# A change to a kernel

A Trainium2 kernel in raw Bass. Each change is traced through the code before it is run; then its result is given, and at the end why.

## The inputs

From the reference program:

~~~python
D_MODEL = 1024
BATCH = 1
SEQ = 512
DEPTH = 2
N_MIXERS = 4
HEAD_DIM = 64
ROPE_THETA = 500000.0
ROT_DIM = HEAD_DIM // 4
Q_BLOCK = 128
A_HEADS = 16
A_KV_HEADS = 4
A_WINDOW = 128
B_HEADS = 16
B_Q_RANK = 384
B_KV_RANK = 256
B_NOPE = 64
B_ROPE = 32
B_V = 64
C_HEADS = 16
C_KV_HEADS = 4
C_CMP_LEN = 32
C_CMP_STRIDE = 16
C_CMP_HIDDEN = 128
C_SEL_LEN = 64
C_N_SEL = 16
C_WINDOW = 512
D_HEADS = 8
D_SUB = 64
M_GROUPS = 4
M_PER_GROUP = 8
M_EXPERTS = M_GROUPS * M_PER_GROUP
M_TOPK = 2
M_HIDDEN = 512
LN_EPS = 1e-5
RMS_EPS = 1e-6
D_MIX = D_MODEL
N_GROUPS = 4
GROUP_WIDTH = D_MIX // N_GROUPS
N_HEADS_GROUP = GROUP_WIDTH // HEAD_DIM
CONF_KERNEL = 31
SHORT_KERNEL = 3
FFN_KERNEL = 3
D_FF = 2816
BLOCK_Q = 128
RET_CHUNK = 128
ROPE_BASE = 10000.0
NORM_EPS = 1e-6
N_IN_SLICES = 12
D_IN = N_IN_SLICES * GROUP_WIDTH
_drawn_inputs = setup_inputs
def setup_inputs(seed=0):
    out = dict(first_inputs(seed))
    for name, value in second_inputs(seed + 1).items():
        if name != "x":
            out[name + "_2"] = value
    return out
def setup_inputs(seed=0):
    import zlib
    import numpy as np
    out = dict(_drawn_inputs(seed))
    spreads = {}
    factors = {'b_q_norm': 7.01, 'b_kv_norm': 3.987, 'conf_dw_b_2': 2.848, 'conf_ln_b_2': 5.999}
    for name, (base, spread) in spreads.items():
        noise = np.random.default_rng([zlib.crc32(name.encode()), seed]).standard_normal(out[name].shape)
        drawn = base * np.exp(spread * noise) if base else spread * noise
        out[name] = jnp.asarray(drawn.astype(out[name].dtype))
    for name, factor in factors.items():
        out[name] = (out[name] * factor).astype(out[name].dtype)
    return out
~~~

## The kernel

This version passes the check below. Parts that the changes do not touch are left out, as marked.

~~~python
import math
from contextlib import ExitStack
import numpy as np
import concourse.bass as bass
from concourse import mybir
F32, BF16, I32, U32 = mybir.dt.float32, mybir.dt.bfloat16, mybir.dt.int32, mybir.dt.uint32
F32R = mybir.dt.float32r
ALU = mybir.AluOpType
ACT = mybir.ActivationFunctionType
AX = mybir.AxisListType
P = 128
SEQ = 512
D = 1024
NT = SEQ // P
ND = D // P
HD = 64
# ... lines 17 to 21 left out
B_HEADS, B_QR, B_KVR, B_NOPE, B_ROPE, B_V = 16, 384, 256, 64, 32, 64
# ... lines 23 to 32 left out
N_SLICES = 12
# ... lines 34 to 39 left out
SB_HEADS = RET_HEADS = 4
C_ID, C_ONE, C_TRISB, C_TRIRANK, C_BLK, C_RA, C_RB, C_RR = range(0, 1024, 128)
# ... lines 42 to 123 left out
class Core:
    def __init__(self, nc, a, out):
        self.nc, self.a, self.out, self.stale = nc, a, out, []
        self.resid = nc.alloc_sbuf_tensor("resid", [P, NT, D], F32)
        self.cst = nc.alloc_sbuf_tensor("cst", [P, C_END], F32)
        self.identb = nc.alloc_sbuf_tensor("identb", [P, P], BF16)
        self.maskab = nc.alloc_sbuf_tensor("maskab", [P, 2 * P], BF16)
        self.masksb = nc.alloc_sbuf_tensor("masksb", [P, P], BF16)
        self.rankb = nc.alloc_sbuf_tensor("rankb", [P, 2, P], BF16)
        self.ps = nc.alloc_psum_tensor("ps", [P, 8, 512], F32)
# ... lines 134 to 143 left out
    def const(self, at, n=P):
        return self.cst[:, at:at + n]
# ... lines 146 to 148 left out
def rope_tile(k, dve, link, raw, rot, tables, tmp, rotated):
    link(dve.tensor_tensor(tmp[:, 0, :], raw, tables[:, 0, :], ALU.mult))
    dve.wait_ge(*rotated)
    link(dve.tensor_tensor(tmp[:, 1, :], rot, tables[:, 1, :], ALU.mult))
# ... lines 153 to 159 left out
class Plan:
    def __init__(self, k, name, at):
        self.nc, self.name, self.at = k.nc, name, at
    def put(self, name, kb, shape, dt=F32):
        end = int(kb * 1024) + math.prod(shape[1:]) * (2 if dt == BF16 else 4)
        assert int(kb * 1024) % 32 == 0 and self.at + end <= self.nc.sbuf_usable_end, (name, self.at + end)
        return self.nc.alloc_sbuf_tensor_at(f"{self.name}_{name}", shape, dt, offset=self.at + int(kb * 1024))
    def split(self, name, hi_kb, lo_kb, shape):
        return self.put(name + "_hi", hi_kb, shape, F32R), self.put(name + "_lo", lo_kb, shape, F32R)
    def row(self, kb, tensors):
        out, at = [], int(kb * 1024)
# ... lines 171 to 300 left out
class AfterMix:
# ... lines 302 to 310 left out
    def add(self, k, dve, t, half, bank):
        n = 2 * t + half
        part = k.resid[:, t, half * 512:(half + 1) * 512]
# ... lines 314 to 321 left out
        for half in range(2):
# ... lines 323 to 353 left out
def window_layer(k, base, layer, r, weights):
    st = Stage(k.nc, "win")
    plan = Plan(k, "win", base)
# ... lines 357 to 363 left out
    bare, tmp, tables = plan.put("bare", 164, [P, 2, SEQ]), plan.put("tmp", 168, [P, 2, SEQ]), plan.put("tables", 172, [P, 2, SEQ])
# ... lines 365 to 373 left out
    K, V, Q, O = 0, 1, 2, 6
# ... lines 375 to 388 left out
    with k.nc.Block() as block:
        @block.sync
        def _(sp):
            def load(p):
# ... lines 393 to 398 left out
                elif p < O:
                    gp, half = (p - Q) // 2, (p - Q) % 2
                    for g in range(2):
                        at = HD * (8 * gp + 4 * g + 2 * half)
# ... lines 403 to 448 left out
        def _(pe):
# ... lines 450 to 481 left out
            def scores(u):
                n, gp, half = units[u]
                w = width(n)
                pe.wait_ge(placed, tile_of(u, 1) + 3)
                if u >= 7:
                    pe.wait_ge(expd, u - 1)
                elif u and u < 6:
                    pe.wait_ge(expd, u)
                for g in range(2):
                    pe.matmul(k.ps[:, pair(u) + g, :].rearrange("p (i c) -> p i c", i=2)[:, :, 0:w], k.identb[:, :],
                              k.maskab[:, 2 * P - w:2 * P].unsqueeze(1).to_broadcast([P, 2, w]), start=True, stop=False)
                for i in range(2):
                    for g in range(2):
                        rows = slice(HD * g, HD * g + HD)
                        ins = pe.matmul(k.ps[:, pair(u) + g, i * 256:i * 256 + w], qT[rows, tile_of(u, i), cols(n)], kT[rows, gp, (n + 1) * P - w:(n + 1) * P],
                                        start=False, stop=i == 1)
                ins.then_inc(scored, 1)
# ... lines 499 to 509 left out
            def mix(u):
                n, gp, half = units[u]
                nk = width(n) // P
                pe.wait_ge(turned_kept, u + 1)
                if u:
                    pe.wait_ge(o_lo, u)
                for kt in range(nk):
                    for g in range(2):
                        at = HD * (2 * gp + g)
                        ins = pe.matmul(k.ps[HD * g:HD * g + HD, 6, 0:2 * P], v[:, n + kt - nk + 1, at:at + HD], probsT[:, kt, 2 * P * g:2 * P * g + 2 * P],
                                        start=kt == 0, stop=kt == nk - 1)
                ins.then_inc(mixed, 1)
# ... lines 522 to 627 left out
        def _(act):
# ... lines 629 to 631 left out
            def high(p):
                free = {3: 2, 4: 6, 5: 8, 6: 10, 7: 12, 8: 14, 9: 14}
                if p in free:
                    act.wait_ge(proj, free[p])
                act.wait_ge(loaded[p % 2], loads_of(p))
                act.activation(laid(p, pieces[p][0][:, :]), as_read(p), ACT.Copy).then_inc(hi_made, 1)
# ... lines 638 to 644 left out
            def exps(u):
# ... lines 646 to 651 left out
                for h in range(4):
                    ins = act.activation(probs[:, b, h, 0:w], heads(u)[:, h, 0:w], ACT.Exp, bias=nm[:, b, h:h + 1],
                                         scale=HD ** -0.5, accum_out=sm[:, b, h:h + 1])
# ... lines 655 to 739 left out
            def low(p):
                dve.wait_ge(hi_made, p + 1)
                hi, lo = pieces[p]
                dve.tensor_tensor(laid(p, lo[:, :]), as_read(p), laid(p, hi[:, :].bitcast(F32)), ALU.subtract).then_inc(lo_made, 1)
# ... lines 744 to 848 left out
class Routes:
    def __init__(self, nc, name):
        self.weight = nc.alloc_sbuf_tensor(f"{name}_weight", [P, TOPK, NT], F32)
        self.take = nc.alloc_sbuf_tensor(f"{name}_take", [P, COLS], I32)
        self.put = nc.alloc_sbuf_tensor(f"{name}_put", [P, COLS], I32)
# ... lines 854 to 867 left out
    def load(self, sp, layer, s, e, before, chunks=range(6)):
# ... lines 869 to 898 left out
    take, put = st.sb("take", [SLOTS, 1], I32), st.sb("put", [P, 1], I32)
# ... lines 900 to 1076 left out
def latent_layer(k, base, layer, before, r, weights):
    st = Stage(k.nc, "lat")
    plan = Plan(k, "lat", base)
# ... lines 1080 to 1087 left out
    bare, tmp, tables = plan.put("bare", 24, [P, 2, SEQ]), plan.put("tmp", 28, [P, 2, SEQ]), plan.put("tables", 44, [P, 2, SEQ])
# ... lines 1089 to 1100 left out
     up, bare_kept, rotated, placed, kr_made, q_kept, k_kept, v_kept, scored, maxed, expd, normed, turned, turned_kept, mixed, o_hi, o_lo, chain) = (
# ... lines 1102 to 1107 left out
    DOWN, UQ, UKV, O = 0, 3, 6, 8
# ... lines 1109 to 1118 left out
    scale = (B_NOPE + B_ROPE) ** -0.5
# ... lines 1120 to 1144 left out
    with k.nc.Block() as block:
        @block.sync
        def _(sp):
            def load(p):
# ... lines 1149 to 1151 left out
                if p < UQ:
                    src = a["b_w_down"][0, :, cuts[p]:cuts[p + 1]].rearrange("(j p) c -> p j c", p=P)
                    dst = dst.rearrange("p (j c) -> p j c", j=ND)
                elif p < UKV:
                    src = a["b_w_uq"][0, (p - UQ) * P:(p - UQ + 1) * P, :]
                elif p < O:
                    src = a["b_w_ukv"][0, (p - UKV) * P:(p - UKV + 1) * P, :]
                else:
                    src = a["b_w_o"][0, (p - O) * 2 * P:(p - O + 1) * 2 * P, :].rearrange("(j p) c -> p j c", p=P)
# ... lines 1161 to 1210 left out
        def _(pe):
# ... lines 1212 to 1216 left out
            def down_tile(m, part):
# ... lines 1218 to 1220 left out
                at = m * P - cuts[p]
# ... lines 1222 to 1229 left out
            def up_unit(i):
# ... lines 1231 to 1233 left out
                if kind in ("qr", "qn"):
# ... lines 1235 to 1237 left out
                    at = D + m * P if kind == "qr" else m * P
# ... lines 1239 to 1257 left out
            def scores(u):
                n, g = units[u]
                w = (n + 1) * P
                if u == 0:
                    pe.wait_ge(placed, 4)
                    pe.wait_ge(kr_made, 4)
                    pe.wait_ge(q_kept, 8)
                    pe.wait_ge(k_kept, 8)
                    pe.wait_ge(v_kept, 2)
                else:
                    pe.wait_ge(expd, u)
                for i in range(4):
                    rows_ = slice(64 * (i % 2), 64 * (i % 2) + 64)
                    pe.matmul(k.ps[:, i, 0:w], qT[rows_, 2 * g + i // 2, cols(n)], kT[rows_, 2 * g + i // 2, 0:w], start=True, stop=False)
                for i in range(4):
                    rows_ = slice(32 * i, 32 * i + 32)
                    pe.matmul(k.ps[:, i, 0:w], qr[rows_, g, cols(n)], kr[rows_, 0:w], start=False, stop=False)
                for i in range(4):
                    ins = pe.matmul(k.ps[:, i, cols(n)], k.identb[:, :], k.maskab[:, P:2 * P], start=False, stop=True)
                ins.then_inc(scored, 1)
            def turn(u, second):
                n, g = units[u]
                done = turns_to(u) + second
# ... lines 1281 to 1287 left out
            def mix(u):
                n, g = units[u]
                pe.wait_ge(turned_kept, turns_to(u + 1))
                pe.wait_ge(v_kept, 2 * (n + 1))
                if u:
                    pe.wait_ge(o_lo, u)
                for pair in range(2):
                    for kt in range(n + 1):
                        for half in range(2):
                            i = 2 * pair + half
                            at = B_V * (4 * g + i)
                            ins = pe.matmul(k.ps[64 * half:64 * half + 64, 6, pair * P:(pair + 1) * P], v[:, kt, at:at + B_V], probsT[:, kt, i * P:(i + 1) * P],
                                            start=kt == 0, stop=kt == n)
                ins.then_inc(mixed, 1)
# ... lines 1302 to 1381 left out
        def _(act):
# ... lines 1383 to 1385 left out
            def high(p):
                if p in (UQ, UQ + 1, UQ + 2):
                    act.wait_ge(weighed, NT)
                elif p == UKV:
                    act.wait_ge(down, 6)
                elif p in (O, O + 1):
                    act.wait_ge(kr_made, 4)
                    act.wait_ge(up, UP[("qn", 7)] + 1)
                elif p >= O + 2:
                    act.wait_ge(up, len(kinds))
                act.wait_ge(loaded[p % 2], 16 * (p // 2 + 1))
                src = raw[:, p % 2, 0:size(p)]
                if split(p):
                    for dst, one in zip(stores(p, 0), parts(p, src)):
                        act.activation(dst, one, ACT.Copy).then_inc(hi_made, 1)
                else:
                    act.activation(whole(p, 0), src, ACT.Copy).then_inc(hi_made, 1)
# ... lines 1403 to 1421 left out
            def keep_up(i):
                kind, m = kinds[i]
                act.wait_ge(up, i + 1)
                src = k.ps[:, up_bank(i), :]
# ... lines 1426 to 1523 left out
        def _(dve):
# ... lines 1525 to 1535 left out
            def low(p):
                dve.wait_ge(hi_made, done_of(p))
                src = raw[:, p % 2, 0:size(p)]
                if split(p):
                    for lo, hi, one in zip(stores(p, 1), stores(p, 0), parts(p, src)):
                        dve.tensor_tensor(lo, one, hi.bitcast(F32), ALU.subtract).then_inc(lo_made, 1)
                else:
                    dve.tensor_tensor(whole(p, 1), src, whole(p, 0).bitcast(F32), ALU.subtract).then_inc(lo_made, 1)
# ... lines 1544 to 1578 left out
            def out_low(u):
                n, g = units[u]
                dve.wait_ge(o_hi, u + 1)
                at = o[1][:, 2 * g:2 * g + 2, cols(n % 2)], o[0][:, 2 * g:2 * g + 2, cols(n % 2)].bitcast(F32)
# ... lines 1583 to 1643 left out
GATE, CONV, SBQ, SBK, SBV, RQ, RK, RV, RG, SCC, SCH, SCB = range(N_SLICES)
UNITS = [(s, i) for s in range(N_SLICES) for i in range(NT if s in (SBV, RV) else 2)]
UNIT = {x: u for u, x in enumerate(UNITS)}
DONE = [UNIT[(s, NT - 1 if s in (SBV, RV) else 1)] + 1 for s in range(N_SLICES)]
OUT_ORDER = (1, 0, 2, 3)
AT_OUT, AT_UP, AT_DOWN = N_SLICES, N_SLICES + OUT_CHUNKS, N_SLICES + OUT_CHUNKS + 2 * STEPS
PIECES = AT_DOWN + STEPS
WHOLE = STEPS - TOKEN_WISE
# ... lines 1652 to 1657 stand in the diff
        self.mix, self.norm = mix, norm
        self.squared, self.biased, self.rooted, self.added, self.scaled, self.turned, self.h_hi, self.h_lo = (
            st.sem(f"{name}_{n}") for n in ("squared", "biased", "rooted", "added", "scaled", "turned", "h_hi", "h_lo"))
        self.step = mix + norm
class Signals:
    def __init__(self, st, l):
        (self.proj, self.kept, self.zeroed, self.tables_in, self.decay_in, self.scored, self.z_kept, self.z_exp, self.ln_done, self.sp_done,
         self.tri_made, self.subbed, self.sb_done, self.sb_mixed, self.y_high, self.y_low, self.spun, self.placed, self.ret_made, self.ret_done,
         self.ret_mixed, self.ro_kept, self.tapped, self.conv_done, self.stat, self.centred, self.squares, self.logs, self.rsd, self.silu_done,
         self.y_made) = (st.sem(f"{n}{l}") for n in (
            "proj", "kept", "zeroed", "tables_in", "decay_in", "scored", "z_kept", "z_exp", "ln_done", "sp_done",
            "tri_made", "subbed", "sb_done", "sb_mixed", "y_high", "y_low", "spun", "placed", "ret_made", "ret_done",
            "ret_mixed", "ro_kept", "tapped", "conv_done", "stat", "centred", "squares", "logs", "rsd", "silu_done", "y_made"))
# ... lines 1671 to 1673 left out
def second_block(k):
    st = Stage(k.nc, "l")
    par, eps = st.sb("par", [P, DEPTH, 3, P]), st.sb("eps", [P, 1])
    ss, sd, rs = (st.sb(n, [P, 5, 2, NT]) for n in ("ss", "sd", "rs"))
    h, w = Split(st, "h", [P, ND, SEQ]), Split(st, "w", [P, 2, 2048])
# ... lines 1679 to 1689 stand in the diff
    conf_sq, ret_sq, ret_rsd = plan.put("conf_sq", 48, [P, 2, SEQ]), plan.put("ret_sq", 32, [P, 2, SEQ]), plan.put("ret_rsd", 80.3125, [P, 2, SEQ])
    y_conf, y_sc = plan.split("y_conf", 48, 44, [P, 2, SEQ]), plan.split("y_sc", 72.25, 68.25, [P, 2, SEQ])
    y_sb, y_ret = plan.put("y_sb", 52.25, [P, 2, 2, SEQ], F32R), plan.put("y_ret", 60.25, [P, 2, 2, SEQ], F32R)
    y_of = lambda f: {0: [x[:, f % 2, :] for x in y_conf], 1: [y_sb[:, f % 2, n, :] for n in range(2)],
# ... lines 1694 to 1728 left out
    unit_bank = lambda u: u if u < 8 else u % 2
# ... lines 1730 to 1740 left out
    with k.nc.Block() as block:
        @block.sync
        def _(sp):
            def load(l, n):
                m = PIECES * l + n
                src, j = source(l, n)
                if m >= 2:
                    sp.wait_ge(lo_made, m - 1)
                sp.dma_start(raw[:, m % 2, :].rearrange("p (j c) -> p j c", j=j), src).then_inc(loaded[m % 2], 16)
# ... lines 1750 to 1754 left out
            for l in range(DEPTH):
# ... lines 1756 to 1762 left out
                for s, at, src in sources:
                    sp.dma_start(rows[at:at + src.shape[0], l, s, :], src).then_inc(rows_in, 16)
            for l in range(DEPTH):
                x = sig[l]
                for n in range(2 if l == 0 else 0, PIECES):
                    load(l, n)
                    if n == 3:
                        sp.wait_ge(x.proj, DONE[CONV])
# ... lines 1771 to 1777 stand in the diff
                broadcast(end_gains[0], "norm_ffn_post_2", l, end_gain_in)
                if l + 1 < DEPTH:
# ... lines 1780 to 1785 left out
        def _(pool):
            pool.memset(eps[:, :], RMS_EPS).then_inc(cleared, 1)
            pool.wait_ge(cleared, 1)
            for l in range(DEPTH):
# ... lines 1790 to 1803 stand in the diff
                pe.wait_ge(g.scaled, t + 1)
# ... lines 1805 to 1809 left out
            def unit(l, u, cols=slice(0, SEQ)):
# ... lines 1811 to 1827 left out
            def in_halves(l, g, one, piece, made):
# ... lines 1829 to 1836 left out
                for q in range(4):
                    one(q, slice(2 * P, SEQ)).then_inc(made, 1)
            def mixer(l):
                x = sig[l]
                def project(u):
                    s, i = UNITS[u]
                    if i == 0:
                        ready(l, s)
                    if u >= 8:
                        pe.wait_ge(x.kept, u - 7 if u < 10 else u - 1)
# ... lines 1847 to 1952 stand in the diff
                project(25)
                pe.wait_ge(x.ro_kept, 2)
                for i in range(2):
                    pe.matmul(work(1 + i, SEQ), k.const(C_BLK), ro[:, i, :], start=True, stop=True).then_inc(x.stat, 1)
                pe.wait_ge(x.squares, 2)
                for i in range(2):
                    ins = pe.matmul(work(3, SEQ), k.const(C_ONE), conf_sq[:, i, :], start=i == 0, stop=i == 1)
                ins.then_inc(x.stat, 1)
                project(26)
                pe.wait_ge(x.squares, 4)
                for i in range(2):
                    pe.matmul(work(i, SEQ), k.const(C_BLK), ret_sq[:, i, :], start=True, stop=True).then_inc(x.stat, 1)
# ... lines 1965 to 2054 left out
        def _(act):
            def high(l, n):
# ... lines 2057 to 2066 left out
                elif n >= AT_UP + 4:
                    act.wait_ge(x.up_made, 4 * (i - 1) + 2 * ((n - AT_UP) % 2) + 2)
                elif n >= AT_UP + 2:
                    act.wait_ge(x.out_made, NT)
                elif n == AT_UP + 1:
                    act.wait_ge(x.y_low, 8)
                elif n == AT_UP:
                    act.wait_ge(x.first_out, 1)
# ... lines 2075 to 2081 stand in the diff
                    if l:
                        act.wait_ge(sig[l - 1].down_made, NT)
                elif l:
# ... lines 2085 to 2087 left out
                act.activation(ring[n][0], raw[:, m % 2, :], ACT.Copy).then_inc(hi_made, 1)
# ... lines 2089 to 2092 left out
            def finish(g, t, made):
# ... lines 2094 to 2096 left out
                if g.mix:
                    act.wait_ge(made, t + 1)
                    act.activation(junk[:, :], tile_banks(t), ACT.Square, accum_out=ss[:, r, 0, t:t + 1]).then_inc(g.squared, 1)
                    root(g, 0, t)
                if g.norm:
                    if g.mix:
                        act.wait_ge(g.added, t + 1)
                    act.activation(junk[:, :], k.resid[:, t, :], ACT.Square, accum_out=ss[:, r, g.mix, t:t + 1]).then_inc(g.squared, 1)
                    root(g, int(g.mix), t)
            def split_high(g, t):
                act.wait_ge(g.turned, t + 1)
                act.activation(tile_cols(h.hi, t), by_column(t), ACT.Copy).then_inc(g.h_hi, 1)
            def finish_all(g, made):
# ... lines 2110 to 2112 left out
                finish(g, 2, made)
                split_high(g, 1)
                finish(g, 3, made)
                split_high(g, 2)
                split_high(g, 3)
            def mixer(l):
                x = sig[l]
                def keep(u, dst, func=ACT.Copy, **kw):
                    act.wait_ge(x.proj, u + 1)
                    act.activation(dst, k.ps[:, unit_bank(u), :], func, **kw).then_inc(x.kept, 1)
# ... lines 2123 to 2153 stand in the diff
                    act.activation(dst, src, ACT.Ln, scale=scale, bias=eps[:, 0:1]).then_inc(x.logs, 1)
                    act.wait_ge(x.logs, rsd)
                    act.activation(dst, dst, ACT.Exp, scale=-0.5).then_inc(x.rsd, 1)
                high(l, 2)
                high(l, 3)
                for i in range(2):
                    keep(i, gate[:, i, :], ACT.Sigmoid)
                for i in range(2):
# ... lines 2162 to 2213 stand in the diff
                    act.activation(conf_sq[:, i, :], gate[:, i, :], ACT.Square).then_inc(x.squares, 1)
                keep(25, sch[:, 1, 2:])
                for i in range(2):
                    act.wait_ge(x.centred, i + 3)
                    act.activation(ret_sq[:, i, :], ro[:, i, :], ACT.Square).then_inc(x.squares, 1)
                inverse_root(conf_rsd[:, :], k.ps[:, 5, :], 4, 1.0 / GW, 1)
                high(l, 13)
                keep(26, scb[:, 0, :])
# ... lines 2222 to 2225 left out
                for i in range(2):
                    act.wait_ge(x.y_made, i + 1)
                    act.activation(gate[:, i, :], gate[:, i, :], ACT.Silu, scale=par[:, l, 1, S_LNG + i:S_LNG + i + 1], bias=par[:, l, 1, S_LNB + i:S_LNB + i + 1]).then_inc(x.silu_done, 1)
                for i in range(2):
                    act.wait_ge(x.silu_done, i + 3)
                    act.activation(y_conf[0][:, i, :], gate[:, i, :], ACT.Copy).then_inc(x.y_high, 1)
                high(l, 14)
                for i in range(2):
                    act.wait_ge(x.y_made, i + 3)
                    act.activation(y_ret[:, i, 0, :], ro[:, i, :], ACT.Copy).then_inc(x.y_high, 1)
# ... lines 2236 to 2293 left out
        def _(dve):
            link = Link(dve, chain)
            def low(l, n):
                m = PIECES * l + n
                hi, lo = ring[n]
                dve.wait_ge(hi_made, m + 1)
                dve.tensor_tensor(lo, raw[:, m % 2, :], hi.bitcast(F32), ALU.subtract).then_inc(lo_made, 1)
# ... lines 2301 to 2306 left out
            def finish(g, t):
# ... lines 2308 to 2313 left out
                if g.norm:
                    inverse_root(g, int(g.mix), t)
                    dve.scalar_tensor_tensor(xn[:, :], k.resid[:, t, :], rs[:, r, int(g.mix), t:t + 1], gains_of(g)[1][:, :], ALU.mult, ALU.mult).then_inc(g.scaled, 1)
            def split_low(g, t):
                dve.wait_ge(g.h_hi, t + 1)
                dve.tensor_tensor(tile_cols(h.lo, t), by_column(t), tile_cols(h.hi, t).bitcast(F32), ALU.subtract).then_inc(g.h_lo, 1)
# ... lines 2320 to 2328 left out
            def mixer(l):
                x = sig[l]
                done_taps = [0]
                def taps(n):
                    for i, c in TAPS[done_taps[0]:done_taps[0] + n]:
                        acc = gate[:, i, :]
                        if c == 0:
                            ins = dve.tensor_scalar(acc, glu[:, i, 0:SEQ], par[:, l, 2, i:i + 1], par[:, l, 1, S_DWB + i:S_DWB + i + 1], ALU.mult, ALU.add)
                        else:
                            dve.wait_ge(x.tapped, 2 * c - 1 + i)
                            ins = dve.scalar_tensor_tensor(acc, glu[:, i, c:c + SEQ], par[:, l, 2, 2 * c + i:2 * c + i + 1], acc, ALU.mult, ALU.add)
# ... lines 2340 to 2370 stand in the diff
                    dve.tensor_tensor(dst, src, hi.bitcast(F32), ALU.subtract).then_inc(x.y_low, 1)
# ... lines 2372 to 2420 stand in the diff
                low(l, 12)
                dve.wait_ge(x.stat, 1)
                for i in range(2):
                    dve.scalar_tensor_tensor(gate[:, i, :], k.ps[:, 2, :], -1.0 / GW, gate[:, i, :], ALU.mult, ALU.add).then_inc(x.centred, 1)
                for i in range(2):
                    dve.wait_ge(x.stat, 2 + i)
                    dve.tensor_tensor(ro[:, i, :], ro[:, i, :], k.ps[:, 3 + i, :], ALU.subtract).then_inc(x.centred, 1)
                for i in range(2):
                    dve.wait_ge(x.kept, 25 + i)
# ... lines 2430 to 2437 left out
                for i in range(2):
# ... lines 2439 to 2441 left out
                    dve.scalar_tensor_tensor(ro[:, i, :], ro[:, i, :], par[:, l, 1, S_RET + i:S_RET + i + 1], rg[:, i, :], ALU.mult, ALU.mult).then_inc(x.y_made, 1)
# ... lines 2443 to 2528 left out
~~~

## The check

Each version is built for the chip and then run in the instruction-level simulator with its race detector on. The run must end, and the outputs must be finite and agree with the reference within bounds. A version can fail by a data race, a semaphore race, a deadlock, NaN or inf, wrong values, a read of memory that it has not written, or a refusal by the build. The simulator fills memory that was never written with NaN and refuses most reads of bytes that still belong to an earlier tile.

## Change 1, to the kernel above

~~~diff
--- before.py
+++ after.py
@@ -1652,6 +1652,8 @@
 TAPS = [(i, c) for c in range(CONF_K) for i in range(2)]
 TRI_AT = (0, 512, 896, 1152)
 TRI = 1280
+CHUNKS, CHUNK_WIDE = ((0,), (1,), (2, 3)), (512, 384, 384)
+TRI_BANKS = ((4, 5, 2), (3, 4, 5))
 wide = lambda kt: SEQ - kt * P
 class Rounds:
     def __init__(self, st, name, mix, norm):
@@ -1679,11 +1681,12 @@
     raw = st.sb("raw", [P, 2, 2048])
     plan = Plan(k, "l", k.nc.sbuf_base)
     z = [plan.put(f"z{n}", 5 * n, [P, TRI]) for n in range(2)]
-    sp_, ln1, wr = plan.put("sp", 10, [P, TRI]), plan.put("ln", 15, [P, TRI]), plan.put("wr", 20, [P, TRI])
+    ln1 = [plan.put(f"ln{n}", 10 + 5 * n, [P, TRI]) for n in range(2)]
+    wr = [plan.put(f"wr{n}", (10, 15, 0, 5)[n], [P, TRI]) for n in range(4)]
     tables, tmp, decay = plan.put("tables", 20, [P, 2, SEQ]), plan.put("tmp", 24, [P, 2, SEQ]), plan.put("decay", 28, [P, RET_HEADS, SEQ])
     vt = plan.put("vt", 36, [P, 2, NT, GW])
     gate, glu = plan.put("gate", 44, [P, 2, SEQ]), plan.put("glu", 48, [P, 2, CONF_K - 1 + SEQ])
-    sbq, rq = plan.put("sbq", 52.25, [P, 2, 2, SEQ]), plan.put("rq", 60.25, [P, 2, 2, SEQ])
+    sbq, rq = plan.put("sbq", 56.25, [P, 2, SEQ]), plan.put("rq", 88.3125, [P, 2, SEQ])
     scc, sch = plan.put("scc", 68.25, [P, 2, SEQ]), plan.put("sch", 72.25, [P, 2, 2 + SEQ])
     sbk, rk, rg, scb, ro = (plan.put(n, 76.3125 + 4 * i, [P, 2, SEQ]) for i, n in enumerate(("sbk", "rk", "rg", "scb", "ro")))
     conf_rsd = plan.put("conf_rsd", 96.3125, [P, SEQ])
@@ -1771,7 +1774,7 @@
                         sp.dma_start(tables[:, :, :], a["k_roper"]).then_inc(x.tables_in, 16)
                         sp.dma_start(decay[:, :, :], a["k_decay"]).then_inc(x.decay_in, 16)
                     if n == AT_OUT:
-                        sp.wait_ge(x.ret_mixed, RET_HEADS)
+                        sp.wait_ge(x.ret_mixed, 2)
                         broadcast(out_gains[0], "norm_mix_post_2", l, x.gains_in)
                         broadcast(out_gains[1], "norm_ffn_pre_2", l, x.gains_in)
                 sp.wait_ge(x.down_used, WHOLE)
@@ -1790,14 +1793,9 @@
                 zeroed = sig[l].zeroed
                 pool.wait_ge(sig[l].proj, DONE[CONV])
                 pool.memset(glu[:, :, 0:CONF_K - 1], 0.0).then_inc(zeroed, 1)
-                for n, q in enumerate((sbq, rq)):
-                    pool.wait_ge(zeroed, 2 * n + 1)
-                    pool.memset(q[64:128, :, 0, :], 0.0).then_inc(zeroed, 1)
-                    pool.wait_ge(zeroed, 2 * n + 2)
-                    pool.memset(q[0:64, :, 1, :], 0.0).then_inc(zeroed, 1)
-                pool.wait_ge(zeroed, 5)
+                pool.wait_ge(zeroed, 1)
                 pool.memset(sch[:, :, 0:2], 0.0).then_inc(zeroed, 1)
-                pool.wait_ge(zeroed, 6)
+                pool.wait_ge(zeroed, 2)
         @block.tensor
         def _(pe):
             def turn(g, t):
@@ -1847,106 +1845,120 @@
                     unit(l, u).then_inc(x.proj, 1)
                 def work(kt, width):
                     return k.ps[:, 2 + kt, 0:width]
-                def scores(hd):
-                    tile, half = hd // 2, hd % 2
+                def pair_scores(tile, c, keys, queries, masked, made):
+                    for kt in CHUNKS[c]:
+                        at = TRI_AT[kt] - TRI_AT[CHUNKS[c][0]]
+                        banks = [k.ps[:, 2 + 2 * (c % 2) + half, :] for half in range(2)]
+                        for half in range(2):
+                            rows_of = slice(64 * half, 64 * half + 64)
+                            ins = pe.matmul(banks[half][:, at:at + wide(kt)], keys[rows_of, tile, kt * P:(kt + 1) * P], queries[rows_of, tile, kt * P:],
+                                            start=True, stop=not masked)
+                            if not masked:
+                                ins.then_inc(made, 1)
+                        if masked:
+                            for half in range(2):
+                                ins = pe.matmul(banks[half][:, at:at + P], k.identb[:, :], k.masksb[:, :], start=False, stop=True)
+                                if kt == CHUNKS[c][-1]:
+                                    ins.then_inc(made, 1)
+                def sb_first(p):
+                    if p == 0:
+                        pe.wait_ge(x.kept, DONE[SBK])
+                    else:
+                        pe.wait_ge(x.subbed, 3 * 2 * p)
+                    pair_scores(p, 0, sbk, sbq, True, x.scored)
+                    pair_scores(p, 1, sbk, sbq, True, x.scored)
+                def sb_last(p):
+                    pe.wait_ge(x.z_kept, 6 * p + 2)
+                    pair_scores(p, 2, sbk, sbq, True, x.scored)
+                def tri(hd):
+                    pe.wait_ge(x.sp_done, hd + 1)
+                    for c in range(3):
+                        if hd % 2 and c:
+                            pe.wait_ge(x.subbed, 3 * (hd - 1) + c)
+                        at = TRI_AT[CHUNKS[c][0]]
+                        for kt in CHUNKS[c]:
+                            o = TRI_AT[kt] - at
+                            for kk in range(kt, NT):
+                                lead = (kk - kt) * P
+                                ins = pe.matmul(k.ps[:, TRI_BANKS[hd % 2][c], o + lead:o + wide(kt)], k.const(C_TRISB if kk == kt else C_ONE),
+                                                ln1[hd % 2][:, TRI_AT[kk]:TRI_AT[kk] + wide(kk)], start=kk == kt, stop=kk == NT - 1)
+                        ins.then_inc(x.tri_made, 1)
+                def pair_mix(p, bank, src, v_at, out):
                     for kt in range(NT):
-                        if hd == 0:
-                            pe.wait_ge(x.kept, DONE[SBK])
-                        elif kt < 2 or hd < 3:
-                            pe.wait_ge(x.subbed, NT * (hd - 1) + kt + 1)
-                        else:
-                            pe.wait_ge(x.subbed, NT * (hd - 1) + kt + 1)
-                        pe.matmul(work(kt, wide(kt)), sbk[:, tile, kt * P:(kt + 1) * P], sbq[:, tile, half, kt * P:], start=True, stop=False)
-                        pe.matmul(work(kt, P), k.identb[:, :], k.masksb[:, :], start=False, stop=True).then_inc(x.scored, 1)
-                def tri(hd):
-                    pe.wait_ge(x.sp_done, NT * (hd + 1))
-                    if hd >= 2:
-                        pe.wait_ge(x.placed, 2 * hd - 2)
-                    for kt in range(NT):
-                        for kk in range(kt, NT):
-                            c = (kk - kt) * P
-                            ins = pe.matmul(k.ps[:, 2 + kt, c:wide(kt)], k.const(C_TRISB if kk == kt else C_ONE), sp_[:, TRI_AT[kk]:TRI_AT[kk] + wide(kk)],
-                                            start=kk == kt, stop=kk == NT - 1)
-                        ins.then_inc(x.tri_made, 1)
-                def mix(hd, bank, src, v_at, done, out):
-                    o = 64 * (hd % 2)
-                    pe.wait_ge(done, NT * (hd + 1))
-                    for kt in range(NT):
-                        ins = pe.matmul(k.ps[o:o + 64, bank, kt * P:SEQ], vt[:, v_at, kt, hd * HD:(hd + 1) * HD], src[:, TRI_AT[kt]:TRI_AT[kt] + wide(kt)],
-                                        start=kt == 0, stop=kt == NT - 1)
+                        for half in range(2):
+                            hd, o = 2 * p + half, 64 * half
+                            ins = pe.matmul(k.ps[o:o + 64, bank, kt * P:SEQ], vt[:, v_at, kt, hd * HD:(hd + 1) * HD], src[half][:, TRI_AT[kt]:TRI_AT[kt] + wide(kt)],
+                                            start=kt == 0, stop=kt == NT - 1)
                     ins.then_inc(out, 1)
-                def sb_mix(hd):
-                    if hd == 2:
+                def sb_mix(p):
+                    pe.wait_ge(x.sb_done, 2 * p + 2)
+                    pe.wait_ge(x.kept, DONE[SBV])
+                    if p:
                         pe.wait_ge(x.y_low, 1)
-                    mix(hd, 6, z[hd % 2], 0, x.sb_done, x.sb_mixed)
+                    pair_mix(p, 6, z, 0, x.sb_mixed)
                 def spin(m):
-                    if m % 2 == 0:
-                        pe.wait_ge(x.z_kept, NT * (3 if m == 0 else 4))
+                    pe.wait_ge(x.kept, DONE[RQ] if m < 2 else DONE[RK])
+                    if m:
+                        pe.wait_ge(x.placed, m)
                     src = ro[:, m, :] if m < 2 else rk[:, m - 2, :]
-                    pe.matmul(work(m % 2, SEQ), k.const(C_RR), src, start=True, stop=True).then_inc(x.spun, 1)
-                def ret_scores(hd):
-                    tile, half = hd // 2, hd % 2
-                    if hd == 0:
+                    pe.matmul(k.ps[:, 7, :], k.const(C_RR), src, start=True, stop=True).then_inc(x.spun, 1)
+                def ret_first(p):
+                    if p == 0:
                         pe.wait_ge(x.placed, 4)
-                    for kt in range(NT):
-                        if hd == 0:
-                            pe.wait_ge(x.subbed, NT * 3 + kt + 1)
-                        else:
-                            pe.wait_ge(x.ret_done, NT * (hd - 1) + kt + 1)
-                        pe.matmul(work(kt, wide(kt)), rk[:, tile, kt * P:(kt + 1) * P], rq[:, tile, half, kt * P:], start=True, stop=True).then_inc(x.ret_made, 1)
-                def ret_mix(hd):
-                    if hd == 2:
+                        pe.wait_ge(x.subbed, 3 * SB_HEADS)
+                    else:
+                        pe.wait_ge(x.ret_done, 8)
+                    pair_scores(p, 0, rk, rq, False, x.ret_made)
+                    pair_scores(p, 1, rk, rq, False, x.ret_made)
+                def ret_last(p):
+                    pe.wait_ge(x.ret_done, 8 * p + 2)
+                    pair_scores(p, 2, rk, rq, False, x.ret_made)
+                def ret_mix(p):
+                    pe.wait_ge(x.ret_done, 8 * p + 8)
+                    pe.wait_ge(x.kept, DONE[RV])
+                    if p:
                         pe.wait_ge(x.ro_kept, 1)
-                    mix(hd, 7, wr, 1, x.ret_done, x.ret_mixed)
-                for u in range(4, 8):
+                    pair_mix(p, 7, wr[2 * p:2 * p + 2], 1, x.ret_mixed)
+                for u in range(4, 9):
                     project(u)
-                project(8)
-                pe.wait_ge(x.zeroed, 6)
-                scores(0)
+                sb_first(0)
                 project(9)
                 project(10)
+                sb_last(0)
                 project(11)
+                project(12)
                 tri(0)
-                scores(1)
-                project(12)
+                project(13)
+                spin(0)
+                tri(1)
+                project(14)
                 sb_mix(0)
-                project(13)
-                tri(1)
-                scores(2)
-                project(14)
-                sb_mix(1)
+                sb_first(1)
                 project(15)
-                pe.wait_ge(x.kept, DONE[RQ])
-                spin(0)
                 spin(1)
+                sb_last(1)
+                project(16)
+                project(17)
+                spin(2)
+                project(18)
                 tri(2)
-                scores(3)
-                project(16)
-                pe.wait_ge(x.kept, DONE[RK])
-                spin(2)
+                project(19)
                 spin(3)
-                project(17)
-                sb_mix(2)
-                project(18)
-                project(19)
                 tri(3)
                 project(20)
-                sb_mix(3)
-                pe.wait_ge(x.kept, DONE[RV])
-                ret_scores(0)
+                ret_first(0)
+                sb_mix(1)
+                ret_last(0)
                 project(21)
                 ret_mix(0)
-                ret_scores(1)
+                ret_first(1)
                 project(22)
+                ret_last(1)
+                project(23)
                 ret_mix(1)
-                ret_scores(2)
-                project(23)
-                ret_mix(2)
-                ret_scores(3)
                 project(24)
-                ret_mix(3)
                 pe.wait_ge(x.conv_done, 1)
-                pe.wait_ge(x.ret_done, NT * 4)
+                pe.wait_ge(x.ret_done, 16)
                 for i in range(2):
                     ins = pe.matmul(work(0, SEQ), k.const(C_ONE), gate[:, i, :], start=i == 0, stop=i == 1)
                 ins.then_inc(x.stat, 1)
@@ -2075,7 +2087,7 @@
                 elif n >= AT_OUT + 2:
                     act.wait_ge(x.proj, DONE[SCH + n - AT_OUT - 2])
                 elif n >= AT_OUT:
-                    act.wait_ge(x.ret_mixed, RET_HEADS)
+                    act.wait_ge(x.ret_mixed, 2)
                 elif n >= 4:
                     act.wait_ge(x.proj, DONE[n - 2])
                 elif n >= 2:
@@ -2123,31 +2135,27 @@
                 def keep_values(u, v_at):
                     act.wait_ge(x.proj, u + 1)
                     act.activation(vt[:, v_at, UNITS[u][1], :], k.ps[:, unit_bank(u), 0:GW], ACT.Copy).then_inc(x.kept, 1)
-                def magnitudes(hd):
-                    for kt in range(NT):
-                        span = slice(TRI_AT[kt], TRI_AT[kt] + wide(kt))
-                        act.wait_ge(x.scored, NT * hd + kt + 1)
-                        act.activation(z[hd % 2][:, span], k.ps[:, 2 + kt, 0:wide(kt)], ACT.Copy)
-                        act.activation(ln1[:, span], k.ps[:, 2 + kt, 0:wide(kt)], ACT.Abs).then_inc(x.z_kept, 1)
+                def magnitudes(p, c):
+                    at = TRI_AT[CHUNKS[c][0]]
+                    span = slice(at, at + CHUNK_WIDE[c])
+                    for half in range(2):
+                        bank = 2 + 2 * (c % 2) + half
+                        act.wait_ge(x.scored, 6 * p + 2 * c + half + 1)
+                        act.activation(z[half][:, span], k.ps[:, bank, 0:CHUNK_WIDE[c]], ACT.Copy)
+                        act.activation(ln1[half][:, span], k.ps[:, bank, 0:CHUNK_WIDE[c]], ACT.Abs).then_inc(x.z_kept, 1)
                 def softplus(hd):
-                    for kt in range(NT):
-                        span = slice(TRI_AT[kt], TRI_AT[kt] + wide(kt))
-                        act.wait_ge(x.z_kept, NT * hd + kt + 1)
-                        act.activation(ln1[:, span], ln1[:, span], ACT.Exp, scale=-1.0).then_inc(x.z_exp, 1)
-                    for kt in range(NT):
-                        span = slice(TRI_AT[kt], TRI_AT[kt] + wide(kt))
-                        act.wait_ge(x.z_exp, NT * hd + kt + 1)
-                        act.activation(ln1[:, span], ln1[:, span], ACT.Ln, bias=1.0).then_inc(x.ln_done, 1)
+                    act.wait_ge(x.z_kept, 6 * (hd // 2) + 6)
+                    act.activation(ln1[hd % 2][:, :], ln1[hd % 2][:, :], ACT.Exp, scale=-1.0).then_inc(x.z_exp, 1)
+                    act.wait_ge(x.z_exp, hd + 1)
+                    act.activation(ln1[hd % 2][:, :], ln1[hd % 2][:, :], ACT.Ln, bias=1.0).then_inc(x.ln_done, 1)
                 def weights(hd):
-                    for kt in range(NT):
-                        span = slice(TRI_AT[kt], TRI_AT[kt] + wide(kt))
-                        act.wait_ge(x.subbed, NT * hd + kt + 1)
-                        act.activation(z[hd % 2][:, span], z[hd % 2][:, span], ACT.Exp).then_inc(x.sb_done, 1)
+                    act.wait_ge(x.subbed, 3 * hd + 3)
+                    act.activation(z[hd % 2][:, :], z[hd % 2][:, :], ACT.Exp).then_inc(x.sb_done, 1)
                 def high_of_sb(i):
-                    act.wait_ge(x.sb_mixed, 2 * i + 2)
+                    act.wait_ge(x.sb_mixed, i + 1)
                     act.activation(y_sb[:, i, 0, :], k.ps[:, 6, :], ACT.Copy).then_inc(x.y_high, 1)
                 def keep_ret(i):
-                    act.wait_ge(x.ret_mixed, 2 * i + 2)
+                    act.wait_ge(x.ret_mixed, i + 1)
                     act.activation(ro[:, i, :], k.ps[:, 7, :], ACT.Copy).then_inc(x.ro_kept, 1)
                 def inverse_root(dst, src, stat, scale, rsd):
                     act.wait_ge(x.stat, stat)
@@ -2162,52 +2170,53 @@
                     keep(2 + i, glu[:, i, CONF_K - 1:])
                 act.preload_act_table_set("natural_log_exp_and_others")
                 high(l, 4)
-                act.wait_ge(x.zeroed, 6)
+                act.wait_ge(x.zeroed, 2)
                 for i in range(2):
-                    act.wait_ge(x.proj, 5 + i)
-                    for half in range(2):
-                        o = 64 * half
-                        ins = act.activation(sbq[o:o + 64, i, half, :], k.ps[o:o + 64, unit_bank(4 + i), :], ACT.Copy, scale=HD ** -0.5)
-                    ins.then_inc(x.kept, 1)
+                    keep(4 + i, sbq[:, i, :], ACT.Copy, scale=HD ** -0.5)
                 for i in range(2):
                     keep(6 + i, sbk[:, i, :])
                 high(l, 5)
                 keep_values(8, 0)
-                magnitudes(0)
+                magnitudes(0, 0)
+                magnitudes(0, 1)
+                keep_values(9, 0)
+                keep_values(10, 0)
+                magnitudes(0, 2)
                 softplus(0)
-                for u in range(9, 12):
-                    keep_values(u, 0)
+                softplus(1)
+                keep_values(11, 0)
                 high(l, 6)
+                keep(12, ro[:, 0, :])
                 weights(0)
-                magnitudes(1)
-                softplus(1)
-                for i in range(2):
-                    keep(12 + i, ro[:, i, :])
+                keep(13, ro[:, 1, :])
                 high(l, 7)
                 weights(1)
-                magnitudes(2)
+                keep(14, rk[:, 0, :])
+                high_of_sb(0)
+                magnitudes(1, 0)
+                magnitudes(1, 1)
+                keep(15, rk[:, 1, :])
+                magnitudes(1, 2)
+                high(l, 8)
+                keep_values(16, 1)
                 softplus(2)
-                for i in range(2):
-                    keep(14 + i, rk[:, i, :])
-                high(l, 8)
+                softplus(3)
+                keep_values(17, 1)
+                keep_values(18, 1)
+                high(l, 9)
                 weights(2)
-                high_of_sb(0)
-                magnitudes(3)
-                softplus(3)
-                for u in range(16, 20):
-                    keep_values(u, 1)
-                high(l, 9)
+                keep_values(19, 1)
                 weights(3)
                 keep(20, rg[:, 0, :])
+                high(l, 10)
                 high_of_sb(1)
                 keep(21, rg[:, 1, :])
-                high(l, 10)
+                keep_ret(0)
                 keep(22, scc[:, 0, :])
-                keep_ret(0)
+                high(l, 11)
                 keep(23, scc[:, 1, :])
-                high(l, 11)
+                keep_ret(1)
                 keep(24, sch[:, 0, 2:])
-                keep_ret(1)
                 high(l, 12)
                 for i in range(2):
                     act.wait_ge(x.centred, i + 1)
@@ -2340,31 +2349,27 @@
                         ins.then_inc(x.tapped, 1)
                     done_taps[0] += n
                 def softplus(hd):
-                    for kt in range(NT):
-                        span = slice(TRI_AT[kt], TRI_AT[kt] + wide(kt))
-                        dve.wait_ge(x.ln_done, NT * hd + kt + 1)
-                        dve.scalar_tensor_tensor(sp_[:, span], z[hd % 2][:, span], 0.0, ln1[:, span], ALU.max, ALU.add).then_inc(x.sp_done, 1)
+                    dve.wait_ge(x.ln_done, hd + 1)
+                    dve.scalar_tensor_tensor(ln1[hd % 2][:, :], z[hd % 2][:, :], 0.0, ln1[hd % 2][:, :], ALU.max, ALU.add).then_inc(x.sp_done, 1)
                 def subtract(hd):
-                    for kt in range(NT):
-                        span = slice(TRI_AT[kt], TRI_AT[kt] + wide(kt))
-                        dve.wait_ge(x.tri_made, NT * hd + kt + 1)
-                        dve.tensor_tensor(z[hd % 2][:, span], z[hd % 2][:, span], k.ps[:, 2 + kt, 0:wide(kt)], ALU.subtract).then_inc(x.subbed, 1)
-                def decayed(hd):
-                    for kt in range(NT):
-                        dve.wait_ge(x.ret_made, NT * hd + kt + 1)
-                        if hd and kt == 0:
-                            dve.wait_ge(x.ret_mixed, hd)
-                        dve.tensor_tensor(wr[:, TRI_AT[kt]:TRI_AT[kt] + wide(kt)], k.ps[:, 2 + kt, 0:wide(kt)], decay[:, hd, 0:wide(kt)], ALU.mult).then_inc(x.ret_done, 1)
+                    for c in range(3):
+                        at = TRI_AT[CHUNKS[c][0]]
+                        part = z[hd % 2][:, at:at + CHUNK_WIDE[c]]
+                        dve.wait_ge(x.tri_made, 3 * hd + c + 1)
+                        dve.tensor_tensor(part, part, k.ps[:, TRI_BANKS[hd % 2][c], 0:CHUNK_WIDE[c]], ALU.subtract).then_inc(x.subbed, 1)
+                def decayed(p, c):
+                    if p and c == 0:
+                        dve.wait_ge(x.sb_mixed, 2)
+                    for kt in CHUNKS[c]:
+                        at = TRI_AT[kt] - TRI_AT[CHUNKS[c][0]]
+                        for half in range(2):
+                            dve.wait_ge(x.ret_made, 8 * p + 2 * kt + half + 1)
+                            dve.tensor_tensor(wr[2 * p + half][:, TRI_AT[kt]:TRI_AT[kt] + wide(kt)], k.ps[:, 2 + 2 * (c % 2) + half, at:at + wide(kt)],
+                                              decay[:, 2 * p + half, 0:wide(kt)], ALU.mult).then_inc(x.ret_done, 1)
                 def rope(m):
                     src = ro[:, m, :] if m < 2 else rk[:, m - 2, :]
-                    rope_tile(k, dve, link, src, k.ps[:, 2 + m % 2, :], tables, tmp, (x.spun, m + 1))
-                    if m < 2:
-                        for half in range(2):
-                            o = 64 * half
-                            ins = dve.tensor_tensor(rq[o:o + 64, m, half, :], tmp[o:o + 64, 0, :], tmp[o:o + 64, 1, :], ALU.add)
-                    else:
-                        ins = dve.tensor_tensor(src, tmp[:, 0, :], tmp[:, 1, :], ALU.add)
-                    ins.then_inc(x.placed, 1)
+                    rope_tile(k, dve, link, src, k.ps[:, 7, :], tables, tmp, (x.spun, m + 1))
+                    dve.tensor_tensor(rq[:, m, :] if m < 2 else src, tmp[:, 0, :], tmp[:, 1, :], ALU.add).then_inc(x.placed, 1)
                     dve.wait_ge(x.placed, m + 1)
                 def low_of_y(n, dst, src, hi):
                     dve.wait_ge(x.y_high, n + 1)
@@ -2372,49 +2377,49 @@
                 low(l, 2)
                 low(l, 3)
                 dve.wait_ge(x.kept, 4)
-                dve.wait_ge(x.zeroed, 6)
+                dve.wait_ge(x.zeroed, 2)
                 link(dve.tensor_tensor(glu[:, :, CONF_K - 1:], glu[:, :, CONF_K - 1:], gate[:, :, :], ALU.mult))
                 taps(8)
                 low(l, 4)
-                taps(10)
+                taps(12)
                 low(l, 5)
                 taps(8)
                 softplus(0)
+                softplus(1)
+                low(l, 6)
                 taps(2)
-                low(l, 6)
                 subtract(0)
-                softplus(1)
                 taps(8)
                 low(l, 7)
                 subtract(1)
-                softplus(2)
-                taps(4)
-                low(l, 8)
                 dve.wait_ge(x.tables_in, 16)
                 dve.wait_ge(x.kept, DONE[RQ])
                 rope(0)
+                taps(6)
+                low_of_y(0, y_sb[:, 0, 1, :], k.ps[:, 6, :], y_sb[:, 0, 0, :])
                 rope(1)
-                subtract(2)
-                low_of_y(0, y_sb[:, 0, 1, :], k.ps[:, 6, :], y_sb[:, 0, 0, :])
+                low(l, 8)
+                softplus(2)
                 softplus(3)
                 dve.wait_ge(x.kept, DONE[RK])
                 rope(2)
+                low(l, 9)
+                subtract(2)
                 rope(3)
-                taps(8)
-                low(l, 9)
                 subtract(3)
                 dve.wait_ge(x.decay_in, 16)
                 taps(4)
-                decayed(0)
+                low(l, 10)
+                decayed(0, 0)
+                decayed(0, 1)
                 low_of_y(1, y_sb[:, 1, 1, :], k.ps[:, 6, :], y_sb[:, 1, 0, :])
-                low(l, 10)
-                decayed(1)
-                taps(4)
-                decayed(2)
-                taps(4)
+                decayed(0, 2)
+                taps(6)
+                decayed(1, 0)
+                decayed(1, 1)
                 low(l, 11)
-                decayed(3)
-                taps(2)
+                decayed(1, 2)
+                taps(8)
                 assert done_taps[0] == len(TAPS)
                 dve.wait_ge(x.tapped, len(TAPS))
                 dve.sem_inc(x.conv_done, 1)
~~~

### Trace

1. The hunks in order.
- Constants: CHUNKS ((0,), (1,), (2,3)), CHUNK_WIDE (512, 384, 384), TRI_BANKS ((4,5,2), (3,4,5)).
- Plan: ln1 pair at 10 and 15 KB; wr[0..3] at 10, 15, 0, 5; sbq at 56.25 and rq at 88.3125, both [P,2,SEQ].
- sync: the AT_OUT wait becomes ret_mixed 2.
- pool: q memsets removed, so zeroed ends at 2.
- tensor: pair_scores, tri, pair mixes, spins through bank 7, and a new order.
- scalar high(): ret_mixed 2.
- scalar mixer: magnitudes per pair and chunk, one-shot softplus and weights, new order.
- vector: softplus, subtract, decayed, rope, and a new order.

2. Plan aliases. A TRI row is 1280*4 = 5120 bytes, so the 5 KB spacing is exact. wr[0] and wr[1] lie on ln1. The last ln1 reader is tri(3), and `pe.wait_ge(x.subbed, 3 * SB_HEADS)` in ret_first(0) needs all tri results before any ret_made. wr[2] and wr[3] lie on z, read by sb_mix(1); `dve.wait_ge(x.sb_mixed, 2)` closes that.

3. sbq covers 56.25 to 60.25, which is y_sb[:,1]. high_of_sb(1) waits sb_mixed 2, after the last sbq read. y_sb[:,0] is 52.25 to 56.25 and clear of it. rq covers the bytes of scb; keep(26, scb) follows keep_ret(1), which waits ret_mixed 2, so rq is dead by then.

4. zeroed. Pool gives 1 for glu and 2 for sch. The printed waits on both ACT and DVE became 2. With half-row operands at partitions 0 and 64 for both keys and queries, the zero halves of q are not needed.

5. Unit numbers: SBV 8-11, RQ 12-13, RK 14-15, RV 16-19, RG 20-21, SCC 22-23, SCH 24-25. So DONE[SBV]=12, DONE[RQ]=14, DONE[RK]=16, DONE[RV]=20, DONE[RG]=22.

6. Score banks: chunk 0 uses 2,3; chunk 1 uses 4,5; chunk 2 uses 2,3. sb_first(0) waits kept 8, so banks 2-7 are evacuated. sb_last(0) waits z_kept 2, both reads of chunk 0. Masked pair_scores increments scored only at the chunk's last kt: 2 per chunk, 6 per pair, matching `6 * p + 2 * c + half + 1`.

7. tri banks. tri(0) writes 4,5,2 after sp_done 1, which implies z_kept 6. tri(1) writes 3,4,5; bank 4 waits subbed 1 and bank 5 waits subbed 2, the reads of tri(0)'s chunks 0 and 1. Within chunk 2, kt=2 takes columns 0:256 and kt=3 takes 256:384. The second start clears the bank's bits, but the kt=2 sum is already complete, so nothing is lost.

8. Second pair. magnitudes(1,0) overwrites z after high_of_sb(0), which waits sb_mixed 1. sb_first(1) waits subbed 6, so all of banks 2-5 have been read.

9. Does the middle of the new order run? high(6) needs proj 12, met by project(11). weights(0) needs subbed 3 from tri(0). spin(0) needs kept 14, from keep(13) after weights(0). high(7) needs proj 14, met by project(13). subtract(1) needs tri(1), then weights(1) and sb_mix(0) go. spin(1) needs placed 1, from rope(0). high(8) needs proj 16, met by project(15). low(8) follows it, then softplus(2) and (3), then tri(2).

10. high(9) needs proj 20, that is project(19). PE reaches it after tri(2), which needs only sp_done 3, and DVE gives that before low(9). low(9) then passes, subtract(2) passes, tri(3) gets subbed 7 and 8, and rope(3) has spun 4. This part progresses.

11. Next on ACT: weights(3), `keep(20, rg[:, 0, :])`, `high(l, 10)`, and only then high_of_sb(1) and keep(21). keep(20) needs proj 21, met by project(20). For n=10 the printed branch is `elif n >= 4: act.wait_ge(x.proj, DONE[n - 2])`, as AT_OUT is 12. DONE[8] = 22 in layer 0, so high(10) needs project(21).

12. Where is project(21) on PE? The order is `project(20)`, `ret_first(0)`, `sb_mix(1)`, `ret_last(0)`, `project(21)`. ret_first(0) needs placed 4 and subbed 12, both met. sb_mix(1) needs sb_done 4, kept 12 and y_low 1, all met. ret_last(0) runs `pe.wait_ge(x.ret_done, 8 * p + 2)`, so it needs ret_done 2. The only increments of ret_done are in DVE's decayed.

13. Does DVE reach decayed(0,0)? Its order is subtract(3), decay_in, taps(4), `low(l, 10)`, `decayed(0, 0)`. low(10) waits `hi_made, m + 1` = 11. highs 0 to 9 give 10, and the eleventh increment is high(10) itself.

14. The cycle in layer 0: DVE low(10) waits for ACT high(10); high(10) waits for proj 22; PE cannot issue project(21) until ret_last(0) passes ret_done 2; ret_done 2 comes from decayed(0,0), behind low(10) on DVE. Each wait sits in one engine's program stream, and none can be met by another increment. The removed order had decayed(0) before low(10), and its PE ret_scores(0) waited only on subbed, so the cycle is new.

15. Could an unseen part free it? The unprinted lines of high() before `elif n >= AT_UP + 4` concern a chain whose printed arm for n=10 is the DONE one. The proj count is one per unit, in order, so 22 cannot come early.

16. Remaining place: unmasked pair_scores chunk 2. ret_made rises after kt=2 half 0 (value 5), and DVE may then read bank 2 columns 0:256 while PE writes kt=3 half 0 to bank 2 columns 256:384. No wait orders the two. The Trainium skill's PSUM page says disjoint columns of one bank and quadrant still collide. This is a real bank conflict, but ret_last(0) never starts, so it is not reached.

17. Ranking: the wait cycle is certain on every schedule and comes before the first ret_last matmul. The bank conflict of step 16 would come only after it. The forecast is a deadlock in layer 0, with DVE at low(10), ACT at high(10) and PE at ret_last(0).

Verdict before the run: it deadlocks (chance of passing: 2 in 100).

### Result

The version deadlocked.

~~~text
DeadlockException: Deadlock detected!
simulate(): machine quiescent with 54 timeline(s) still parked — deadlock:
  core 0 I-13767: parked on SemWait { wait: SyncWait { sync_type: semaphore, id: 197, ant_name: Some("l_proj0"), wait_mode: sem_ge_imm, wait_value: Some(22), wait_reg: None }, receive_overhead_ns: 4 }
  core 0 I-15047: parked on SemWait { wait: SyncWait { sync_type: semaphore, id: 207, ant_name: Some("l_hi_made"), wait_mode: sem_ge_imm, wait_value: Some(11), wait_reg: None }, receive_overhead_ns: 7 }
  core 0 I-7376: parked on SemWait { wait: SyncWait { sync_type: semaphore, id: 206, ant_name: Some("l_lo_made"), wait_mode: sem_ge_imm, wait_value: Some(11), wait_reg: None }, receive_overhead_ns: 0 }
[cut]
~~~

## Trying a fix

Step 14 found this ring: `l_proj0` at 22 is ACT in `high(l, 10)`, `l_hi_made` at 11 is DVE in `low(l, 10)`, and `l_lo_made` at 11 is the sync load of piece 12, waiting behind them. Step 16's bank overlap is mended too.

~~~diff
--- before.py
+++ after.py
@@ -2364,5 +2364,5 @@
                         at = TRI_AT[kt] - TRI_AT[CHUNKS[c][0]]
                         for half in range(2):
-                            dve.wait_ge(x.ret_made, 8 * p + 2 * kt + half + 1)
+                            dve.wait_ge(x.ret_made, 8 * p + 2 * CHUNKS[c][-1] + half + 1)
                             dve.tensor_tensor(wr[2 * p + half][:, TRI_AT[kt]:TRI_AT[kt] + wide(kt)], k.ps[:, 2 + 2 * (c % 2) + half, at:at + wide(kt)],
                                               decay[:, 2 * p + half, 0:wide(kt)], ALU.mult).then_inc(x.ret_done, 1)
@@ -2410,7 +2410,7 @@
                 dve.wait_ge(x.decay_in, 16)
                 taps(4)
-                low(l, 10)
                 decayed(0, 0)
                 decayed(0, 1)
+                low(l, 10)
                 low_of_y(1, y_sb[:, 1, 1, :], k.ps[:, 6, :], y_sb[:, 1, 0, :])
                 decayed(0, 2)
~~~

With `decayed(0, 0)` first, `ret_done` reaches 2 without piece 10, so `ret_last(0)` and `project(21)` run and `high(l, 10)` gets 22. `low(l, 10)` still precedes `project(24)`. Chunk 2 now waits for 7 and 8 of `ret_made`, both supplied by `ret_last(0)` alone. The later waits, up to `low(l, 11)` and `decayed(1, 2)`, also close, and the taps total 62. The risk left is an alias in the unprinted plan or ring. Chance of passing: 85 in 100.

The patched version passed the check.

The run confirms that the ring is gone and that no later wait up to the end deadlocks; the patched version was not run on a chip. The patch cures the fault. The hunk on `ret_made` was not tested alone, so the run does not prove it; it orders each kt=2 multiply of chunk 2 after the kt=3 matmul into the same bank. By the printed lines, `project(21)` ahead of `ret_last(0)` would also open the ring (not run).

## Why change 1 failed

The deciding rule comes from the code: an in-order queue must not hold a wait ahead of the work that lets the wait's producer advance. Before the change `decayed(0)` stood before `low(l, 10)`, and `ret_scores(0)` waited on `placed` and `subbed`, not on `ret_done`.

For the second fault, the rule is that another engine's read of a PSUM bank must not overlap in time a matmul into the same bank and quadrant, disjoint columns included. Here a wait for the last matmul into the bank meets it. The old `ret_scores` gave each kt a bank of its own.

A chip would hang too: the hang page of the Trainium skill names unsatisfiable semaphore waits as a cause.

The trace in hindsight. Steps 11 to 14 decided it, and their counts hold. One clause of step 14 is false: the old `ret_scores(0)` did not wait only on `subbed`, since it also ran `pe.wait_ge(x.placed, 4)`. It did not wait on `ret_done`, so the conclusion that the cycle is new stands. Step 15 leaned on left-out arms of `high`; the parked wait on `l_proj0` settles that doubt.

The second fault, in step 16, was not reached in the failing run. The patched version does not have it: half 0 of pair 0 waits for 7 and half 1 for 8, after the last write of each bank.

To carry over. When a change reorders work on several in-order engines, follow each wait that crosses engines (here the weight-piece steps `high`, `low` and `project`, and `ret_done`) around all queues and check that no wait sits ahead of the work that its own producer's engine needs in order to advance. Where several matmuls fill one bank, check that no other engine's read can overlap a later matmul into the same bank and quadrant; a wait for the last one is the simple way.
